# A change to a kernel

A Trainium2 kernel in Tile for eight cores. Each change is traced through the code before it is run; then its result is given, and at the end why.

## The inputs

From the reference program:

~~~python
D_MODEL = 1024
BATCH = 1
SEQ = 1024
DEPTH = 1
PLE_DIM = 256
N_DIFF_HEADS = 8
DIFF_HEAD_DIM = 64
DIFF_V_DIM = 2 * DIFF_HEAD_DIM
N_RET_HEADS = 4
RET_KEY_DIM = 128
RET_VAL_DIM = 2 * RET_KEY_DIM
D_FF = 4 * D_MODEL
Q_BLOCK = 128
RET_CHUNK = 128
EPS = 1e-6
DIFF_QK_W = N_DIFF_HEADS * 2 * DIFF_HEAD_DIM
DIFF_V_W = N_DIFF_HEADS * DIFF_V_DIM
RET_QK_W = N_RET_HEADS * RET_KEY_DIM
RET_V_W = N_RET_HEADS * RET_VAL_DIM
IN_SPLITS = (DIFF_QK_W, DIFF_QK_W, DIFF_V_W,
             RET_QK_W, RET_QK_W, RET_V_W, RET_V_W,
             D_MODEL, D_MODEL)
D_IN = sum(IN_SPLITS)
kernel_name = "hybrid_diffattn_retention_gated_block"
_drawn_inputs = setup_float32
def setup_float32(seed: int = 0) -> dict:
    key = jax.random.key(0)
    ks = jax.random.split(key, 24)
    f32 = jnp.float32
    nrm = lambda k, shape, s: (jax.random.normal(k, shape, f32) * s)
    gain = lambda k, shape: 1.0 + 0.02 * jax.random.normal(k, shape, f32)
    L = DEPTH
    return {
        "x": nrm(ks[0], (BATCH, SEQ, D_MODEL), 1.0),
        "p": nrm(ks[1], (DEPTH, BATCH, SEQ, PLE_DIM), 1.0),
        "g_mix": gain(ks[2], (L, D_MODEL)),
        "w_in": nrm(ks[3], (L, D_MODEL, D_IN), D_MODEL ** -0.5),
        "lam_q1": nrm(ks[4], (L, DIFF_HEAD_DIM), 0.1),
        "lam_k1": nrm(ks[5], (L, DIFF_HEAD_DIM), 0.1),
        "lam_q2": nrm(ks[6], (L, DIFF_HEAD_DIM), 0.1),
        "lam_k2": nrm(ks[7], (L, DIFF_HEAD_DIM), 0.1),
        "g_diff_sub": gain(ks[8], (L, DIFF_V_DIM)),
        "g_ret_sub": gain(ks[9], (L, N_RET_HEADS, RET_VAL_DIM)),
        "w_branch_diff": nrm(ks[10], (L, DIFF_V_W, D_MODEL), DIFF_V_W ** -0.5),
        "w_branch_ret": nrm(ks[11], (L, RET_V_W, D_MODEL), RET_V_W ** -0.5),
        "w_out": nrm(ks[12], (L, D_MODEL, D_MODEL), D_MODEL ** -0.5),
        "g_mlp": gain(ks[13], (L, D_MODEL)),
        "w_ff1": nrm(ks[14], (L, D_MODEL, D_FF), D_MODEL ** -0.5),
        "w_ff2": nrm(ks[15], (L, D_FF, D_MODEL), D_FF ** -0.5),
        "g_ple": gain(ks[16], (L, D_MODEL)),
        "w_ple_gate": nrm(ks[17], (L, D_MODEL, D_MODEL), D_MODEL ** -0.5),
        "w_ple": nrm(ks[18], (L, PLE_DIM, D_MODEL), PLE_DIM ** -0.5),
        "g_final": gain(ks[19], (D_MODEL,)),
    }
def setup_float32(seed=0):
    import zlib
    import numpy as np
    out = dict(_drawn_inputs(seed))
    spreads = {}
    factors = {'g_mix': 2.93,
     'lam_k1': 4.391,
     'lam_q2': 4.605,
     'g_diff_sub': 178.721,
     'g_ret_sub': 75.953,
     'g_mlp': 10.022,
     'g_ple': 200.0,
     'g_final': 22.994,
     'p': 8.0,
     'w_ple_gate': 8.0,
     'w_ple': 8.0}
    for name, (base, spread) in spreads.items():
        noise = np.random.default_rng([zlib.crc32(name.encode()), seed]).standard_normal(out[name].shape)
        drawn = base * np.exp(spread * noise) if base else spread * noise
        out[name] = __import__('jax').numpy.asarray(drawn.astype(out[name].dtype))
    for name, factor in factors.items():
        out[name] = (out[name] * factor).astype(out[name].dtype)
    return out
def setup_inputs():
    return {k: jnp.asarray(v).astype(jnp.bfloat16) for k, v in setup_float32(0).items()}
~~~

## The kernel

This version passes the check below.

~~~python
import numpy as np
import concourse.bass as bass
import concourse.tile as tile
from concourse import mybir
F32 = mybir.dt.float32
F16 = mybir.dt.float16
BF16 = mybir.dt.bfloat16
ACT = mybir.ActivationFunctionType
ALU = mybir.AluOpType
GROUPS = [list(range(8))]
EPS = 1e-6
P = 128
NT = 8
def input_shard_spec():
    return {}
def _tables():
    f = np.float64
    ident = np.eye(P, dtype=np.float16)
    q = np.arange(P)[:, None].astype(f)
    u = np.arange(1024)[None, :].astype(f)
    bias = np.zeros((8, P, 1024), np.float16)
    for h in range(8):
        slope = 2.0 ** (-(h + 1))
        dist = q + 896 - u
        bias[h] = np.where(dist >= 0, -slope * dist, -60000.0).astype(np.float16)
    m = np.arange(P).astype(f)
    dm = np.zeros((8, P, P), np.float16)
    cst = np.zeros((8, P, 4), np.float32)
    for c in range(8):
        g = np.log(1.0 - 2.0 ** (-5.0 - (c // 2)))
        dm[c] = np.where(m[None, :] >= m[:, None], np.exp(-g * (m[:, None] + 1)), 0.0)
        cst[c, :, 0] = np.exp(g * (P - 1 - m))
        cst[c, :, 1] = np.exp(g * (m + 1))
        cst[c, :, 2] = np.exp(g * P)
    return ident, bias, dm, cst
def kernel(tc, ins, outs):
    nc = tc.nc
    out = outs[0]
    ident_np, bias_np, dm_np, cst_np = _tables()
    ident_d = nc.inline_tensor(ident_np, name="ident_tab")
    bias_d = nc.inline_tensor(bias_np, name="bias_tab")
    dm_d = nc.inline_tensor(dm_np, name="dm_tab")
    cst_d = nc.inline_tensor(cst_np, name="cst_tab")
    pid = nc.sync.partition_id()
    w_in = ins["w_in"]
    from contextlib import ExitStack
    with ExitStack() as st:
        const = st.enter_context(tc.sbuf_pool(name="const", bufs=1))
        ring = st.enter_context(tc.sbuf_pool(name="ring", bufs=7))
        work = st.enter_context(tc.sbuf_pool(name="work", bufs=2))
        attn_stack = ExitStack()
        small = st.enter_context(tc.sbuf_pool(name="small", bufs=4))
        attn = attn_stack.enter_context(tc.sbuf_pool(name="attn", bufs=1))
        big = st.enter_context(tc.psum_pool(name="big", bufs=2))
        mm = st.enter_context(tc.psum_pool(name="mm", bufs=4))
        def wtile(dt=BF16):
            return ring.tile([P, NT, 1024], dt, name="w", tag="w")
        def load_w(src, cols=None):
            t = wtile()
            nc.sync.dma_start(out=t[:], in_=src.rearrange("(k p) c -> p k c", p=P))
            return t
        ident = const.tile([P, P], F16, name="ident")
        nc.sync.dma_start(out=ident[:], in_=ident_d[:, :])
        gmix = attn.tile([P, 1024], BF16, name="gmix")
        nc.sync.dma_start(out=gmix[:], in_=ins["g_mix"][0, :].partition_broadcast(P))
        xs = []
        for t in range(NT):
            xt = work.tile([P, 1024], BF16, name="xt", tag="xt", bufs=2)
            nc.sync.dma_start(out=xt[:], in_=ins["x"][0, t * P:(t + 1) * P, :])
            xs.append(xt)
        def w_sec(dst, off):
            nc.sync.dma_start(
                out=dst, in_=w_in[0, :, bass.ds(off, P)].rearrange("(k p) c -> p k c", p=P)
            )
        wa = wtile()
        head = pid // 2
        odd = pid % 2
        w_sec(wa[:, :, 0:128], pid * 128)
        w_sec(wa[:, :, 128:256], pid * 128 + 1024)
        w_sec(wa[:, :, 256:384], head * 128 + 3072)
        w_sec(wa[:, :, 384:512], head * 128 + 3584)
        w_sec(wa[:, :, 512:640], pid * 128 + 2048)
        w_sec(wa[:, :, 640:768], pid * 128 + 4096)
        w_sec(wa[:, :, 768:896], head * 256 + odd * (-128) + 4224)
        w_sec(wa[:, :, 896:1024], pid * 128 + 5120)
        biasT = attn.tile([P, 1024], F16, name="biasT")
        nc.sync.dma_start(out=biasT[:], in_=bias_d[bass.ds(pid, 1), :, :].rearrange("o p f -> p (o f)"))
        dmT = attn.tile([P, P], F16, name="dmT")
        nc.sync.dma_start(out=dmT[:], in_=dm_d[bass.ds(pid, 1), :, :].rearrange("o p f -> p (o f)"))
        cst = const.tile([P, 4], F32, name="cst")
        nc.sync.dma_start(out=cst[:], in_=cst_d[bass.ds(pid, 1), :, :].rearrange("o p f -> p (o f)"))
        kdec, qdec, cdec = cst[:, 0:1], cst[:, 1:2], cst[:, 2:3]
        lamt = const.tile([P, 4, 64], BF16, name="lamt")
        for j, n in enumerate(("lam_q1", "lam_k1", "lam_q2", "lam_k2")):
            nc.sync.dma_start(out=lamt[:, j, :], in_=ins[n][0, :].partition_broadcast(P))
        gcol = const.tile([P, 2], BF16, name="gcol")
        nc.sync.dma_start(out=gcol[:, 0:1], in_=ins["g_diff_sub"][0, :].rearrange("(p o) -> p o", o=1))
        nc.sync.dma_start(
            out=gcol[:, 1:2],
            in_=ins["g_ret_sub"].rearrange("l h v -> (l h v)")[bass.ds(pid * 128, 128)].rearrange("(p o) -> p o", o=1),
        )
        xown = const.tile([P, 1024], BF16, name="xown")
        nc.sync.dma_start(out=xown[:], in_=ins["x"][0, bass.ds(pid * 128, 128), :])
        pown = const.tile([P, 256], BF16, name="pown")
        nc.sync.dma_start(out=pown[:], in_=ins["p"][0, 0, bass.ds(pid * 128, 128), :])
        wga = load_w(w_in[0, :, 6144:7168])
        wgr = load_w(w_in[0, :, 7168:8192])
        wbr = load_w(ins["w_branch_ret"][0, :, :])
        wbd = load_w(ins["w_branch_diff"][0, :, :])
        wpl = const.tile([P, 2, 1024], BF16, name="wpl")
        nc.sync.dma_start(out=wpl[:], in_=ins["w_ple"][0, :, :].rearrange("(k p) c -> p k c", p=P))
        gbc = {}
        for n in ("g_mlp", "g_ple"):
            gbc[n] = const.tile([P, 1024], BF16, name=n)
            nc.sync.dma_start(out=gbc[n][:], in_=ins[n][0, :].partition_broadcast(P))
        gbc["g_final"] = const.tile([P, 1024], BF16, name="g_final")
        nc.sync.dma_start(out=gbc["g_final"][:], in_=ins["g_final"][:].partition_broadcast(P))
        mhalf = const.tile([P, 1], F32, name="mhalf")
        nc.vector.memset(mhalf[:], -0.5)
        gc32 = const.tile([P, 2], F32, name="gc32")
        nc.vector.tensor_scalar(gc32[:, 0:1], gcol[:, 0:1], 0.8, None, ALU.mult)
        nc.vector.tensor_copy(gc32[:, 1:2], gcol[:, 1:2])
        lprod = const.tile([P, 2, 64], F32, name="lprod")
        lsum = const.tile([P, 2], F32, name="lsum")
        for j in range(2):
            nc.vector.tensor_tensor(lprod[:, j, :], lamt[:, 2 * j, :], lamt[:, 2 * j + 1, :], ALU.mult)
        nc.vector.reduce_sum(lsum[:], lprod[:], axis=mybir.AxisListType.X)
        lexp = const.tile([P, 2], F32, name="lexp")
        nc.scalar.activation(lexp[:], lsum[:], ACT.Exp)
        neglam = const.tile([P, 1], F32, name="neglam")
        nc.vector.scalar_tensor_tensor(neglam[:], lexp[:, 1:2], -0.2, lexp[:, 0:1], ALU.add, ALU.subtract)
        def rstd_of(ss, n, name):
            r = small.tile([P, 1], F32, name=name)
            nc.vector.tensor_scalar(r[:], ss, 1.0 / n, EPS, ALU.mult, ALU.add)
            nc.gpsimd.tensor_tensor(r[:], r[:], mhalf[:], ALU.pow)
            return r
        hT = wtile(F16)
        def transpose8(dst, src):
            pt = mm.tile([P, NT, P], F16, name="pt", tag="mm")
            for k in range(NT):
                nc.tensor.transpose(pt[:, k, :], src[:, k * P:(k + 1) * P], ident[:])
            nc.scalar.copy(dst[:, 0:4], pt[:, 0:4])
            nc.vector.tensor_copy(dst[:, 4:8], pt[:, 4:8])
        for t in range(NT):
            sq = work.tile([P, 1024], BF16, name="sq", tag="sq", bufs=1)
            ss = small.tile([P, 1], F32, name="ss")
            nc.scalar.activation(sq[:], xs[t][:], ACT.Square, accum_out=ss[:])
            r = rstd_of(ss[:], 1024, "r")
            h = work.tile([P, 1024], F16, name="h", tag="h")
            nc.vector.scalar_tensor_tensor(h[:], xs[t][:], r[:], gmix[:], ALU.mult, ALU.mult)
            transpose8(hT[:, :, t * P:(t + 1) * P], h)
        pidv = nc.vector.partition_id()
        hown = const.tile([P, NT, P], F16, name="hown")
        nc.vector.tensor_copy(hown[:], hT[:, :, bass.ds(pidv * 128, 128)])
        qz = attn.tile([P, 2, 1024], F16, name="qz")
        nc.gpsimd.memset(qz[64:128, 0, :], 0.0)
        nc.gpsimd.memset(qz[0:64, 1, :], 0.0)
        kT = attn.tile([P, 1024], F16, name="kT")
        qrT = attn.tile([P, 1024], F16, name="qrT")
        krT = attn.tile([P, 1024], F16, name="krT")
        vv = attn.tile([P, NT, P], F16, name="vv")
        vr = attn.tile([P, NT, 256], F16, name="vr")
        sil = attn.tile([P, NT, P], F16, name="sil")
        def projT(j, c):
            ps = mm.tile([P, 512], F32, name="ps", tag="mm")
            for k in range(NT):
                nc.tensor.matmul(ps[:], wa[:, k, j * P:(j + 1) * P], hT[:, k, c * 512:(c + 1) * 512],
                                 start=(k == 0), stop=(k == NT - 1))
            return ps
        for c in range(2):
            cs = slice(c * 512, (c + 1) * 512)
            ps = projT(2, c)
            nc.scalar.copy(qrT[:, cs], ps[:])
            ps = projT(3, c)
            nc.scalar.activation(krT[:, cs], ps[:], ACT.Copy, scale=float(128 ** -0.5))
            for t in range(c * 4, c * 4 + 4):
                ps = mm.tile([P, 512], F32, name="ps", tag="mm")
                for k in range(NT):
                    nc.tensor.matmul(ps[:], hT[:, k, t * P:(t + 1) * P], wa[:, k, 512:1024],
                                     start=(k == 0), stop=(k == NT - 1))
                nc.scalar.copy(vv[:, t, :], ps[:, 0:128])
                nc.vector.tensor_copy(vr[:, t, :], ps[:, 128:384])
                th = attn.tile([P, P], F32, name="th", tag="th", bufs=2)
                nc.scalar.activation(th[:], ps[:, 384:512], ACT.Tanh, scale=0.5)
                nc.vector.tensor_scalar(th[:], th[:], 0.5, 0.5, ALU.mult, ALU.add)
                nc.vector.tensor_tensor(sil[:, t, :], ps[:, 384:512], th[:], ALU.mult)
            ps = projT(0, c)
            nc.scalar.activation(qz[0:64, 0, cs], ps[0:64, :], ACT.Copy, scale=0.125)
            nc.vector.tensor_scalar(qz[64:128, 1, cs], ps[64:128, :], 0.125, None, ALU.mult)
            ps = projT(1, c)
            nc.vector.tensor_copy(kT[:, cs], ps[:])
        yrT = attn.tile([P, NT, P], F16, name="yrT")
        yrA = const.tile([P, NT, P], F16, name="yrA")
        R = attn.tile([P, 256], F32, name="R")
        for i in range(NT):
            cs = slice(i * P, (i + 1) * P)
            ps = mm.tile([P, P], F32, name="ps", tag="mm")
            nc.tensor.matmul(ps[:], krT[:, cs], qrT[:, cs], start=True, stop=True)
            s16 = attn.tile([P, P], F16, name="s16", tag="s16", bufs=2)
            nc.vector.tensor_tensor(s16[:], ps[:], dmT[:], ALU.mult)
            po = mm.tile([P, 256], F32, name="po", tag="mm")
            nc.tensor.matmul(po[:], s16[:], vr[:, i, :], start=True, stop=(i == 0))
            if i > 0:
                nc.tensor.matmul(po[:], qrT[:, cs], R16[:], start=False, stop=True)
            if i < NT - 1:
                pk = mm.tile([P, P], F16, name="pk", tag="mm")
                nc.tensor.transpose(pk[:], krT[:, cs], ident[:])
                kd = attn.tile([P, P], F16, name="kd", tag="kd", bufs=2)
                nc.scalar.activation(kd[:], pk[:], ACT.Copy, scale=kdec)
                pr = mm.tile([P, 256], F32, name="pr", tag="mm")
                nc.tensor.matmul(pr[:], kd[:], vr[:, i, :], start=True, stop=True)
                if i == 0:
                    nc.vector.tensor_copy(R[:], pr[:])
                else:
                    nc.vector.scalar_tensor_tensor(R[:], R[:], cdec, pr[:], ALU.mult, ALU.add)
                R16 = attn.tile([P, 256], F16, name="R16", tag="R16", bufs=2)
                nc.gpsimd.tensor_copy(R16[:], R[:])
            sq2 = attn.tile([P, 256], F32, name="sq2", tag="sq2", bufs=2)
            ss = small.tile([P, 1], F32, name="ss")
            nc.scalar.activation(sq2[:], po[:], ACT.Square, scale=qdec, accum_out=ss[:])
            r = rstd_of(ss[:], 256, "r")
            nc.vector.tensor_tensor(r[:], r[:], qdec, ALU.mult)
            y16 = attn.tile([P, P], F16, name="y16", tag="y16", bufs=2)
            nc.vector.scalar_tensor_tensor(y16[:], po[:, 0:128], r[:], sil[:, i, :], ALU.mult, ALU.mult)
            pt = mm.tile([P, P], F16, name="pt2", tag="mm")
            nc.tensor.transpose(pt[:], y16[:], ident[:])
            nc.scalar.activation(yrT[:, i, :], pt[:], ACT.Copy, scale=gc32[:, 1:2])
        def a2a(dst, src):
            with tc.collective(replica_groups=GROUPS, shared_outs=[dst[:]], sems=1) as cc:
                (recv,) = cc.sems
                inc = cc.remote_dma_broadcast_einops(dst[:], src[:], remote_sem=recv, rearrange="R p S f -> S p R f")
                cc.wait_inc(recv, inc, acquire=[dst[:]])
        a2a(yrA, yrT)
        yaT = attn.tile([P, NT, P], F16, name="yaT")
        yaA = const.tile([P, NT, P], F16, name="yaA")
        for i in range(NT):
            n = (i + 1) * P
            l2 = small.tile([P, 2], F32, name="l2")
            pexp = []
            for c in range(2):
                sc = big.tile([P, 1024], F32, name="sc", tag="big")
                for n0 in range(0, n, 512):
                    n1 = min(n, n0 + 512)
                    nc.tensor.matmul(sc[:, n0:n1], qz[:, c, i * P:(i + 1) * P], kT[:, n0:n1], start=True, stop=True)
                mx = small.tile([P, 1], F32, name="mx")
                nc.vector.tensor_tensor_reduce(
                    out=sc[:, :n], in0=sc[:, :n], in1=biasT[:, 1024 - n:], scale=-1.0, scalar=3.0e38,
                    op0=ALU.add, op1=ALU.min, accum_out=mx[:])
                pe = attn.tile([P, 1024], F16, name="pe", tag="pe", bufs=4)
                nc.scalar.activation(pe[:, :n], sc[:, :n], ACT.Exp, scale=-1.0, bias=mx[:], accum_out=l2[:, c:c + 1])
                pexp.append(pe)
            rec = small.tile([P, 2], F32, name="rec")
            nc.vector.reciprocal(rec[:], l2[:])
            dg = attn.tile([P, 2, P], F16, name="dg", tag="dg", bufs=2)
            nc.vector.tensor_scalar(dg[:, 0, :], ident[:], rec[:, 0:1], None, ALU.mult)
            nc.vector.tensor_scalar(dg[:, 1, :], ident[:], rec[:, 1:2], neglam[:], ALU.mult, ALU.mult)
            aT = attn.tile([P, NT, P], F16, name="aT", tag="aT", bufs=2)
            for g in range(0, i + 1, 4):
                g1 = min(i + 1, g + 4)
                pa = mm.tile([P, 4, P], F32, name="pa", tag="mm")
                for k in range(g, g1):
                    for c in range(2):
                        nc.tensor.matmul(pa[:, k - g, :], pexp[c][:, k * P:(k + 1) * P], dg[:, c, :],
                                         start=(c == 0), stop=(c == 1))
                nc.any.tensor_copy(aT[:, g:g1, :], pa[:, 0:g1 - g, :])
            po = mm.tile([P, P], F32, name="po", tag="mm")
            for k in range(i + 1):
                nc.tensor.matmul(po[:], aT[:, k, :], vv[:, k, :], start=(k == 0), stop=(k == i))
            sq2 = attn.tile([P, 256], F32, name="sq2", tag="sq2", bufs=2)
            ss = small.tile([P, 1], F32, name="ss")
            nc.scalar.activation(sq2[:, 0:128], po[:], ACT.Square, accum_out=ss[:])
            r = rstd_of(ss[:], 128, "r")
            y16 = attn.tile([P, P], F16, name="y16", tag="y16", bufs=2)
            nc.vector.tensor_scalar(y16[:], po[:], r[:], None, ALU.mult)
            pt = mm.tile([P, P], F16, name="pt2", tag="mm")
            nc.tensor.transpose(pt[:], y16[:], ident[:])
            nc.scalar.activation(yaT[:, i, :], pt[:], ACT.Copy, scale=gc32[:, 0:1])
        a2a(yaA, yaT)
        attn_stack.close()
        late = st.enter_context(tc.sbuf_pool(name="late", bufs=1, reuse_waits="tile"))
        def rowmm(lhs, w, half, nk=NT):
            ps = mm.tile([P, 512], F32, name="ps", tag="mm")
            for k in range(nk):
                nc.tensor.matmul(ps[:], lhs[:, k, :], w[:, k, half * 512:(half + 1) * 512],
                                 start=(k == 0), stop=(k == nk - 1))
            return ps
        sg = const.tile([P, 2, 1024], F16, name="sg")
        for j, w in enumerate((wga, wgr)):
            for hf in range(2):
                ps = rowmm(hown, w, hf)
                d = sg[:, j, hf * 512:(hf + 1) * 512]
                nc.scalar.activation(d, ps[:], ACT.Tanh, scale=0.5)
                nc.vector.tensor_scalar(d, d, 0.5, 0.5, ALU.mult, ALU.add)
        pp = const.tile([P, 1024], F32, name="pp")
        p16 = const.tile([P, 256], F16, name="p16")
        nc.vector.tensor_copy(p16[:], pown[:])
        ppt = mm.tile([P, 2, P], F16, name="ppt", tag="mm")
        for k in range(2):
            nc.tensor.transpose(ppt[:, k, :], p16[:, k * P:(k + 1) * P], ident[:])
        pT = const.tile([P, 2, P], F16, name="pT")
        nc.vector.tensor_copy(pT[:], ppt[:])
        for hf in range(2):
            ps = rowmm(pT, wpl, hf, nk=2)
            nc.scalar.copy(pp[:, hf * 512:(hf + 1) * 512], ps[:])
        wo = load_w(ins["w_out"][0, :, :])
        wf1 = [load_w(ins["w_ff1"][0, :, j * 1024:(j + 1) * 1024]) for j in range(4)]
        wf2 = [load_w(ins["w_ff2"][0, j * 1024:(j + 1) * 1024, :]) for j in range(4)]
        wpg = load_w(ins["w_ple_gate"][0, :, :])
        mixed = late.tile([P, 1024], F32, name="mixed")
        for hf in range(2):
            s = slice(hf * 512, (hf + 1) * 512)
            ps = rowmm(yrA, wbr, hf)
            nc.vector.tensor_tensor(mixed[:, s], ps[:], sg[:, 1, s], ALU.mult)
        m16 = late.tile([P, 1024], F16, name="m16")
        for hf in range(2):
            s = slice(hf * 512, (hf + 1) * 512)
            ps = rowmm(yaA, wbd, hf)
            tmp = late.tile([P, 512], F32, name="tmp", tag="tmp", bufs=2)
            nc.vector.tensor_tensor(tmp[:], ps[:], sg[:, 0, s], ALU.mult)
            nc.vector.tensor_tensor(m16[:, s], tmp[:], mixed[:, s], ALU.add)
        rowT = late.tile([P, NT, P], F16, name="rowT")
        transpose8(rowT, m16)
        x1 = late.tile([P, 1024], F32, name="x1")
        for hf in range(2):
            s = slice(hf * 512, (hf + 1) * 512)
            ps = rowmm(rowT, wo, hf)
            nc.vector.tensor_tensor(x1[:, s], ps[:], xown[:, s], ALU.add)
        def norm_rows(dst, src, g):
            sq = work.tile([P, 1024], BF16, name="sq", tag="sq", bufs=1)
            ss = small.tile([P, 1], F32, name="ss")
            nc.scalar.activation(sq[:], src[:], ACT.Square, accum_out=ss[:])
            r = rstd_of(ss[:], 1024, "r")
            nc.vector.scalar_tensor_tensor(dst[:], src[:], r[:], gbc[g][:], ALU.mult, ALU.mult)
        h2 = work.tile([P, 1024], F16, name="h", tag="h")
        norm_rows(h2, x1, "g_mlp")
        h2T = late.tile([P, NT, P], F16, name="h2T")
        transpose8(h2T, h2)
        fT = late.tile([P, 32, P], F16, name="fT")
        for b in range(8):
            ps = mm.tile([P, 4, P], F32, name="ps", tag="mm")
            for j in range(4):
                f = b * 4 + j
                for k in range(NT):
                    nc.tensor.matmul(ps[:, j, :], wf1[f // 8][:, k, (f % 8) * P:(f % 8 + 1) * P], h2T[:, k, :],
                                     start=(k == 0), stop=(k == NT - 1))
            rl = late.tile([P, 4, P], F32, name="rl", tag="rl", bufs=2)
            nc.scalar.activation(rl[:], ps[:], ACT.Relu)
            nc.vector.tensor_tensor(fT[:, b * 4:b * 4 + 4, :], rl[:], rl[:], ALU.mult)
        x2 = late.tile([P, 1024], F32, name="x2")
        px = big.tile([P, 2, 512], F32, name="px", tag="big")
        for f in range(32):
            for hf in range(2):
                nc.tensor.matmul(px[:, hf, :], fT[:, f, :], wf2[f // 8][:, f % 8, hf * 512:(hf + 1) * 512],
                                 start=(f == 0), stop=(f == 31))
        for hf in range(2):
            s = slice(hf * 512, (hf + 1) * 512)
            nc.vector.tensor_tensor(x2[:, s], px[:, hf, :], x1[:, s], ALU.add)
        h3 = work.tile([P, 1024], F16, name="h", tag="h")
        norm_rows(h3, x2, "g_ple")
        h3T = late.tile([P, NT, P], F16, name="h3T")
        transpose8(h3T, h3)
        x3 = late.tile([P, 1024], F32, name="x3")
        for hf in range(2):
            s = slice(hf * 512, (hf + 1) * 512)
            ps = rowmm(h3T, wpg, hf)
            gt = late.tile([P, 512], F32, name="tmp", tag="tmp", bufs=2)
            nc.scalar.activation(gt[:], ps[:], ACT.Tanh, scale=0.5)
            nc.vector.tensor_scalar(gt[:], gt[:], 0.5, 0.5, ALU.mult, ALU.add)
            nc.vector.tensor_tensor(gt[:], gt[:], pp[:, s], ALU.mult)
            nc.vector.tensor_tensor(x3[:, s], gt[:], x2[:, s], ALU.add)
        yo = late.tile([P, 1024], BF16, name="yo")
        norm_rows(yo, x3, "g_final")
        every = ring.tile([P, NT, 1024], BF16, name="every", tag="w")
        with tc.collective(replica_groups=GROUPS, shared_outs=[every[:]], sems=1) as cc:
            (recv,) = cc.sems
            inc = cc.remote_dma_broadcast_einops(every[:], yo[:], remote_sem=recv, repeat="R p f -> S p R f")
            cc.wait_inc(recv, inc, acquire=[every[:]])
        nc.sync.dma_start(out=out[0].rearrange("(r p) f -> p r f", p=P), in_=every[:])
~~~

## The check

Each version is built for the chip and then run in the instruction-level simulator with its race detector on. The run must end, and the outputs must be finite and agree with the reference within bounds. A version can fail by a data race, a semaphore race, a deadlock, NaN or inf, wrong values, a read of memory that it has not written, or a refusal by the build. The simulator fills memory that was never written with NaN and refuses most reads of bytes that still belong to an earlier tile. Tile gives a tile its slot at its first write; tiles of one tag take their slots in the order in which the code first writes them, while other ready work may be reordered; a deadlock over slots is found when the kernel is built. The race detector takes semaphore waits and drains, with what follows from them, as order. Queue order serves between TensorE's matmuls and transposes, except in the row-tile case below; on another engine it does not order a compute instruction's write after an earlier compute instruction's read, whatever the distance. It also counts as data races, when nothing orders them, two engines on one PSUM bank and 32-partition quadrant, reads included; two matmuls from different row tiles of one tiling mode into one bank and quadrant; and two Pool instructions in which different Q7 cores both read or both write the same 16 partitions, the cores being counted from each operand's start partition. A wait on an engine's compute instruction covers its earlier compute instructions. Most reads of SBUF or PSUM bytes last written under another tensor's name are refused, padding included.

## Change 1, to the kernel above

~~~diff
--- before.py
+++ after.py
@@ -1,4 +1,5 @@
 import numpy as np
+from contextlib import ExitStack
 import concourse.bass as bass
 import concourse.tile as tile
 from concourse import mybir
@@ -43,152 +44,232 @@
     cst_d = nc.inline_tensor(cst_np, name="cst_tab")
     pid = nc.sync.partition_id()
     w_in = ins["w_in"]
-    from contextlib import ExitStack
     with ExitStack() as st:
         const = st.enter_context(tc.sbuf_pool(name="const", bufs=1))
-        ring = st.enter_context(tc.sbuf_pool(name="ring", bufs=7))
+        ring = st.enter_context(tc.sbuf_pool(name="ring", bufs=13))
         work = st.enter_context(tc.sbuf_pool(name="work", bufs=2))
+        small = st.enter_context(tc.sbuf_pool(name="small", bufs=4))
         attn_stack = ExitStack()
-        small = st.enter_context(tc.sbuf_pool(name="small", bufs=4))
         attn = attn_stack.enter_context(tc.sbuf_pool(name="attn", bufs=1))
         big = st.enter_context(tc.psum_pool(name="big", bufs=2))
-        mm = st.enter_context(tc.psum_pool(name="mm", bufs=4))
-        def wtile(dt=BF16):
-            return ring.tile([P, NT, 1024], dt, name="w", tag="w")
-        def load_w(src, cols=None):
-            t = wtile()
-            nc.sync.dma_start(out=t[:], in_=src.rearrange("(k p) c -> p k c", p=P))
-            return t
-        ident = const.tile([P, P], F16, name="ident")
-        nc.sync.dma_start(out=ident[:], in_=ident_d[:, :])
-        gmix = attn.tile([P, 1024], BF16, name="gmix")
-        nc.sync.dma_start(out=gmix[:], in_=ins["g_mix"][0, :].partition_broadcast(P))
-        xs = []
-        for t in range(NT):
-            xt = work.tile([P, 1024], BF16, name="xt", tag="xt", bufs=2)
-            nc.sync.dma_start(out=xt[:], in_=ins["x"][0, t * P:(t + 1) * P, :])
-            xs.append(xt)
+        mm = st.enter_context(tc.psum_pool(name="mm", bufs=2))
+        at = st.enter_context(tc.psum_pool(name="at", bufs=2))
+        def slot(shape, dt=BF16):
+            return ring.tile(shape, dt, name="w", tag="w")
+        def load_cols(src):
+            r = []
+            for j in range(src.shape[1] // 512):
+                t = slot([P, NT, 512])
+                nc.sync.dma_start(out=t[:], in_=src[:, j * 512:(j + 1) * 512].rearrange("(k p) c -> p k c", p=P))
+                r.append(t)
+            return r
+        def load_rows(src):
+            r = []
+            for j in range(src.shape[0] // 512):
+                t = slot([P, 4, 1024])
+                nc.sync.dma_start(out=t[:], in_=src[j * 512:(j + 1) * 512, :].rearrange("(k p) c -> p k c", p=P))
+                r.append(t)
+            return r
         def w_sec(dst, off):
             nc.sync.dma_start(
                 out=dst, in_=w_in[0, :, bass.ds(off, P)].rearrange("(k p) c -> p k c", p=P)
             )
-        wa = wtile()
         head = pid // 2
         odd = pid % 2
-        w_sec(wa[:, :, 0:128], pid * 128)
-        w_sec(wa[:, :, 128:256], pid * 128 + 1024)
-        w_sec(wa[:, :, 256:384], head * 128 + 3072)
-        w_sec(wa[:, :, 384:512], head * 128 + 3584)
-        w_sec(wa[:, :, 512:640], pid * 128 + 2048)
-        w_sec(wa[:, :, 640:768], pid * 128 + 4096)
-        w_sec(wa[:, :, 768:896], head * 256 + odd * (-128) + 4224)
-        w_sec(wa[:, :, 896:1024], pid * 128 + 5120)
+        ident = const.tile([P, P], F16, name="ident")
+        gmix = attn.tile([P, 1024], BF16, name="gmix")
+        xs = [slot([P, 4, 1024]) for _ in range(2)]
+        def load_x(t):
+            nc.sync.dma_start(out=xs[t // 4][:, t % 4, :], in_=ins["x"][0, t * P:(t + 1) * P, :])
+        load_x(0)
+        nc.sync.dma_start(out=ident[:], in_=ident_d[:, :])
+        nc.sync.dma_start(out=gmix[:], in_=ins["g_mix"][0, :].partition_broadcast(P))
+        for t in range(1, 4):
+            load_x(t)
+        wq = slot([P, NT, 384])
+        w_sec(wq[:, :, 0:128], pid * 128)
+        w_sec(wq[:, :, 128:256], pid * 128 + 1024)
+        for t in range(4, 8):
+            load_x(t)
+        w_sec(wq[:, :, 256:384], pid * 128 + 2048)
         biasT = attn.tile([P, 1024], F16, name="biasT")
         nc.sync.dma_start(out=biasT[:], in_=bias_d[bass.ds(pid, 1), :, :].rearrange("o p f -> p (o f)"))
+        lamt = const.tile([P, 4, 64], BF16, name="lamt")
+        for j, n in enumerate(("lam_q1", "lam_k1", "lam_q2", "lam_k2")):
+            nc.sync.dma_start(out=lamt[:, j, :], in_=ins[n][0, :].partition_broadcast(P))
+        wr = slot([P, NT, 256])
+        w_sec(wr[:, :, 0:128], head * 128 + 3072)
+        w_sec(wr[:, :, 128:256], head * 128 + 3584)
+        wv = slot([P, NT, 384])
+        w_sec(wv[:, :, 0:128], pid * 128 + 4096)
+        w_sec(wv[:, :, 128:256], head * 256 + odd * (-128) + 4224)
+        w_sec(wv[:, :, 256:384], pid * 128 + 5120)
         dmT = attn.tile([P, P], F16, name="dmT")
         nc.sync.dma_start(out=dmT[:], in_=dm_d[bass.ds(pid, 1), :, :].rearrange("o p f -> p (o f)"))
         cst = const.tile([P, 4], F32, name="cst")
         nc.sync.dma_start(out=cst[:], in_=cst_d[bass.ds(pid, 1), :, :].rearrange("o p f -> p (o f)"))
         kdec, qdec, cdec = cst[:, 0:1], cst[:, 1:2], cst[:, 2:3]
-        lamt = const.tile([P, 4, 64], BF16, name="lamt")
-        for j, n in enumerate(("lam_q1", "lam_k1", "lam_q2", "lam_k2")):
-            nc.sync.dma_start(out=lamt[:, j, :], in_=ins[n][0, :].partition_broadcast(P))
         gcol = const.tile([P, 2], BF16, name="gcol")
         nc.sync.dma_start(out=gcol[:, 0:1], in_=ins["g_diff_sub"][0, :].rearrange("(p o) -> p o", o=1))
         nc.sync.dma_start(
             out=gcol[:, 1:2],
             in_=ins["g_ret_sub"].rearrange("l h v -> (l h v)")[bass.ds(pid * 128, 128)].rearrange("(p o) -> p o", o=1),
         )
+        hT = [ring.tile([P, NT, 512], F16, name="hT", tag="hT", bufs=2) for _ in range(2)]
         xown = const.tile([P, 1024], BF16, name="xown")
         nc.sync.dma_start(out=xown[:], in_=ins["x"][0, bass.ds(pid * 128, 128), :])
         pown = const.tile([P, 256], BF16, name="pown")
         nc.sync.dma_start(out=pown[:], in_=ins["p"][0, 0, bass.ds(pid * 128, 128), :])
-        wga = load_w(w_in[0, :, 6144:7168])
-        wgr = load_w(w_in[0, :, 7168:8192])
-        wbr = load_w(ins["w_branch_ret"][0, :, :])
-        wbd = load_w(ins["w_branch_diff"][0, :, :])
+        wga = load_cols(w_in[0, :, 6144:7168])
+        wgr = load_cols(w_in[0, :, 7168:8192])
         wpl = const.tile([P, 2, 1024], BF16, name="wpl")
         nc.sync.dma_start(out=wpl[:], in_=ins["w_ple"][0, :, :].rearrange("(k p) c -> p k c", p=P))
+        wbr = load_cols(ins["w_branch_ret"][0, :, :])
+        wbd = load_cols(ins["w_branch_diff"][0, :, :])
         gbc = {}
-        for n in ("g_mlp", "g_ple"):
+        for n in ("g_mlp", "g_ple", "g_final"):
             gbc[n] = const.tile([P, 1024], BF16, name=n)
-            nc.sync.dma_start(out=gbc[n][:], in_=ins[n][0, :].partition_broadcast(P))
-        gbc["g_final"] = const.tile([P, 1024], BF16, name="g_final")
-        nc.sync.dma_start(out=gbc["g_final"][:], in_=ins["g_final"][:].partition_broadcast(P))
+            src = ins[n][:] if n == "g_final" else ins[n][0, :]
+            nc.sync.dma_start(out=gbc[n][:], in_=src.partition_broadcast(P))
+        wo = load_cols(ins["w_out"][0, :, :])
+        wf1 = load_cols(ins["w_ff1"][0, :, :])
+        wf2 = load_rows(ins["w_ff2"][0, :, :])
+        wpg = load_cols(ins["w_ple_gate"][0, :, :])
         mhalf = const.tile([P, 1], F32, name="mhalf")
         nc.vector.memset(mhalf[:], -0.5)
         gc32 = const.tile([P, 2], F32, name="gc32")
-        nc.vector.tensor_scalar(gc32[:, 0:1], gcol[:, 0:1], 0.8, None, ALU.mult)
-        nc.vector.tensor_copy(gc32[:, 1:2], gcol[:, 1:2])
         lprod = const.tile([P, 2, 64], F32, name="lprod")
         lsum = const.tile([P, 2], F32, name="lsum")
-        for j in range(2):
-            nc.vector.tensor_tensor(lprod[:, j, :], lamt[:, 2 * j, :], lamt[:, 2 * j + 1, :], ALU.mult)
-        nc.vector.reduce_sum(lsum[:], lprod[:], axis=mybir.AxisListType.X)
         lexp = const.tile([P, 2], F32, name="lexp")
-        nc.scalar.activation(lexp[:], lsum[:], ACT.Exp)
         neglam = const.tile([P, 1], F32, name="neglam")
-        nc.vector.scalar_tensor_tensor(neglam[:], lexp[:, 1:2], -0.2, lexp[:, 0:1], ALU.add, ALU.subtract)
         def rstd_of(ss, n, name):
             r = small.tile([P, 1], F32, name=name)
             nc.vector.tensor_scalar(r[:], ss, 1.0 / n, EPS, ALU.mult, ALU.add)
             nc.gpsimd.tensor_tensor(r[:], r[:], mhalf[:], ALU.pow)
             return r
-        hT = wtile(F16)
         def transpose8(dst, src):
-            pt = mm.tile([P, NT, P], F16, name="pt", tag="mm")
+            pt = at.tile([P, NT, P], F16, name="pt", tag="at")
             for k in range(NT):
                 nc.tensor.transpose(pt[:, k, :], src[:, k * P:(k + 1) * P], ident[:])
             nc.scalar.copy(dst[:, 0:4], pt[:, 0:4])
             nc.vector.tensor_copy(dst[:, 4:8], pt[:, 4:8])
-        for t in range(NT):
-            sq = work.tile([P, 1024], BF16, name="sq", tag="sq", bufs=1)
-            ss = small.tile([P, 1], F32, name="ss")
-            nc.scalar.activation(sq[:], xs[t][:], ACT.Square, accum_out=ss[:])
-            r = rstd_of(ss[:], 1024, "r")
-            h = work.tile([P, 1024], F16, name="h", tag="h")
-            nc.vector.scalar_tensor_tensor(h[:], xs[t][:], r[:], gmix[:], ALU.mult, ALU.mult)
-            transpose8(hT[:, :, t * P:(t + 1) * P], h)
-        pidv = nc.vector.partition_id()
-        hown = const.tile([P, NT, P], F16, name="hown")
-        nc.vector.tensor_copy(hown[:], hT[:, :, bass.ds(pidv * 128, 128)])
         qz = attn.tile([P, 2, 1024], F16, name="qz")
         nc.gpsimd.memset(qz[64:128, 0, :], 0.0)
         nc.gpsimd.memset(qz[0:64, 1, :], 0.0)
         kT = attn.tile([P, 1024], F16, name="kT")
+        vv = attn.tile([P, NT, P], F16, name="vv")
         qrT = attn.tile([P, 1024], F16, name="qrT")
         krT = attn.tile([P, 1024], F16, name="krT")
-        vv = attn.tile([P, NT, P], F16, name="vv")
         vr = attn.tile([P, NT, 256], F16, name="vr")
         sil = attn.tile([P, NT, P], F16, name="sil")
-        def projT(j, c):
+        def projT(w, j, c):
             ps = mm.tile([P, 512], F32, name="ps", tag="mm")
             for k in range(NT):
-                nc.tensor.matmul(ps[:], wa[:, k, j * P:(j + 1) * P], hT[:, k, c * 512:(c + 1) * 512],
+                nc.tensor.matmul(ps[:], w[:, k, j * P:(j + 1) * P], hT[c][:, k, :],
                                  start=(k == 0), stop=(k == NT - 1))
             return ps
         for c in range(2):
             cs = slice(c * 512, (c + 1) * 512)
-            ps = projT(2, c)
+            for t in range(c * 4, c * 4 + 4):
+                xt = xs[c][:, t % 4, :]
+                sq = work.tile([P, 1024], BF16, name="sq", tag="sq", bufs=1)
+                ss = small.tile([P, 1], F32, name="ss")
+                nc.scalar.activation(sq[:], xt, ACT.Square, accum_out=ss[:])
+                r = rstd_of(ss[:], 1024, "r")
+                h = work.tile([P, 1024], F16, name="h", tag="h")
+                nc.vector.scalar_tensor_tensor(h[:], xt, r[:], gmix[:], ALU.mult, ALU.mult)
+                transpose8(hT[c][:, :, (t % 4) * P:(t % 4 + 1) * P], h)
+            ps = projT(wq, 0, c)
+            nc.scalar.activation(qz[0:64, 0, cs], ps[0:64, :], ACT.Copy, scale=0.125)
+            nc.vector.tensor_scalar(qz[64:128, 1, cs], ps[64:128, :], 0.125, None, ALU.mult)
+            ps = projT(wq, 1, c)
+            nc.scalar.copy(kT[:, cs], ps[:])
+            ps = mm.tile([P, 4, P], F32, name="ps", tag="mm")
+            for t in range(4):
+                for k in range(NT):
+                    nc.tensor.matmul(ps[:, t, :], hT[c][:, k, t * P:(t + 1) * P], wq[:, k, 256:384],
+                                     start=(k == 0), stop=(k == NT - 1))
+            nc.vector.tensor_copy(vv[:, c * 4:c * 4 + 4, :], ps[:])
+        hown = const.tile([P, NT, P], F16, name="hown")
+        nc.vector.tensor_scalar(gc32[:, 0:1], gcol[:, 0:1], 0.8, None, ALU.mult)
+        nc.vector.tensor_copy(gc32[:, 1:2], gcol[:, 1:2])
+        for j in range(2):
+            nc.vector.tensor_tensor(lprod[:, j, :], lamt[:, 2 * j, :], lamt[:, 2 * j + 1, :], ALU.mult)
+        nc.vector.reduce_sum(lsum[:], lprod[:], axis=mybir.AxisListType.X)
+        nc.scalar.activation(lexp[:], lsum[:], ACT.Exp)
+        nc.vector.scalar_tensor_tensor(neglam[:], lexp[:, 1:2], -0.2, lexp[:, 0:1], ALU.add, ALU.subtract)
+        yaT = attn.tile([P, NT, P], F16, name="yaT")
+        yaA = const.tile([P, NT, P], F16, name="yaA")
+        def att_scores(i):
+            n = (i + 1) * P
+            l2 = small.tile([P, 2], F32, name="l2")
+            pexp = []
+            for c in range(2):
+                sc = big.tile([P, 1024], F32, name="sc", tag="big")
+                for n0 in range(0, n, 512):
+                    n1 = min(n, n0 + 512)
+                    nc.tensor.matmul(sc[:, n0:n1], qz[:, c, i * P:(i + 1) * P], kT[:, n0:n1], start=True, stop=True)
+                mx = small.tile([P, 1], F32, name="mx")
+                nc.vector.tensor_tensor_reduce(
+                    out=sc[:, :n], in0=sc[:, :n], in1=biasT[:, 1024 - n:], scale=-1.0, scalar=3.0e38,
+                    op0=ALU.add, op1=ALU.min, accum_out=mx[:])
+                pe = attn.tile([P, 1024], F16, name="pe", tag="pe", bufs=4)
+                nc.scalar.activation(pe[:, :n], sc[:, :n], ACT.Exp, scale=-1.0, bias=mx[:], accum_out=l2[:, c:c + 1])
+                pexp.append(pe)
+            return pexp, l2
+        def att_out(i, pexp, l2):
+            n = (i + 1) * P
+            rec = small.tile([P, 2], F32, name="rec")
+            nc.vector.reciprocal(rec[:], l2[:])
+            p0, p1 = pexp
+            nc.vector.tensor_scalar(p0[:, :n], p0[:, :n], rec[:, 0:1], None, ALU.mult)
+            nc.vector.tensor_scalar(p1[:, :n], p1[:, :n], rec[:, 1:2], neglam[:], ALU.mult, ALU.mult)
+            nc.vector.tensor_tensor(p0[:, :n], p0[:, :n], p1[:, :n], ALU.add)
+            aT = attn.tile([P, NT, P], F16, name="aT", tag="aT", bufs=2)
+            pa = at.tile([P, NT, P], F16, name="pa", tag="at")
+            for k in range(i + 1):
+                nc.tensor.transpose(pa[:, k, :], p0[:, k * P:(k + 1) * P], ident[:])
+            nc.scalar.copy(aT[:, 0:i + 1, :], pa[:, 0:i + 1, :])
+            po = at.tile([P, P], F32, name="po", tag="at")
+            for k in range(i + 1):
+                nc.tensor.matmul(po[:], aT[:, k, :], vv[:, k, :], start=(k == 0), stop=(k == i))
+            sq2 = attn.tile([P, 256], F32, name="sq2", tag="sq2", bufs=2)
+            ss = small.tile([P, 1], F32, name="ss")
+            nc.scalar.activation(sq2[:, 0:128], po[:], ACT.Square, accum_out=ss[:])
+            r = rstd_of(ss[:], 128, "r")
+            y16 = attn.tile([P, P], F16, name="y16", tag="y16", bufs=2)
+            nc.vector.tensor_scalar(y16[:], po[:], r[:], None, ALU.mult)
+            pt = at.tile([P, P], F16, name="pt2", tag="at")
+            nc.tensor.transpose(pt[:], y16[:], ident[:])
+            nc.scalar.activation(yaT[:, i, :], pt[:], ACT.Copy, scale=gc32[:, 0:1])
+        prev = None
+        for i in range(NT):
+            cur = att_scores(i)
+            if prev is not None:
+                att_out(i - 1, *prev)
+            prev = cur
+        att_out(NT - 1, *prev)
+        def a2a(dst, src):
+            with tc.collective(replica_groups=GROUPS, shared_outs=[dst[:]], sems=1) as cc:
+                (recv,) = cc.sems
+                inc = cc.remote_dma_broadcast_einops(dst[:], src[:], remote_sem=recv, rearrange="R p S f -> S p R f")
+                cc.wait_inc(recv, inc, acquire=[dst[:]])
+        for c in range(2):
+            cs = slice(c * 512, (c + 1) * 512)
+            ps = projT(wr, 0, c)
             nc.scalar.copy(qrT[:, cs], ps[:])
-            ps = projT(3, c)
+            ps = projT(wr, 1, c)
             nc.scalar.activation(krT[:, cs], ps[:], ACT.Copy, scale=float(128 ** -0.5))
             for t in range(c * 4, c * 4 + 4):
                 ps = mm.tile([P, 512], F32, name="ps", tag="mm")
                 for k in range(NT):
-                    nc.tensor.matmul(ps[:], hT[:, k, t * P:(t + 1) * P], wa[:, k, 512:1024],
+                    nc.tensor.matmul(ps[:, 0:384], hT[c][:, k, (t % 4) * P:(t % 4 + 1) * P], wv[:, k, :],
                                      start=(k == 0), stop=(k == NT - 1))
-                nc.scalar.copy(vv[:, t, :], ps[:, 0:128])
-                nc.vector.tensor_copy(vr[:, t, :], ps[:, 128:384])
+                nc.scalar.copy(vr[:, t, :], ps[:, 0:256])
                 th = attn.tile([P, P], F32, name="th", tag="th", bufs=2)
-                nc.scalar.activation(th[:], ps[:, 384:512], ACT.Tanh, scale=0.5)
+                nc.scalar.activation(th[:], ps[:, 256:384], ACT.Tanh, scale=0.5)
                 nc.vector.tensor_scalar(th[:], th[:], 0.5, 0.5, ALU.mult, ALU.add)
-                nc.vector.tensor_tensor(sil[:, t, :], ps[:, 384:512], th[:], ALU.mult)
-            ps = projT(0, c)
-            nc.scalar.activation(qz[0:64, 0, cs], ps[0:64, :], ACT.Copy, scale=0.125)
-            nc.vector.tensor_scalar(qz[64:128, 1, cs], ps[64:128, :], 0.125, None, ALU.mult)
-            ps = projT(1, c)
-            nc.vector.tensor_copy(kT[:, cs], ps[:])
+                nc.vector.tensor_tensor(sil[:, t, :], ps[:, 256:384], th[:], ALU.mult)
         yrT = attn.tile([P, NT, P], F16, name="yrT")
         yrA = const.tile([P, NT, P], F16, name="yrA")
         R = attn.tile([P, 256], F32, name="R")
@@ -225,64 +306,17 @@
             pt = mm.tile([P, P], F16, name="pt2", tag="mm")
             nc.tensor.transpose(pt[:], y16[:], ident[:])
             nc.scalar.activation(yrT[:, i, :], pt[:], ACT.Copy, scale=gc32[:, 1:2])
-        def a2a(dst, src):
-            with tc.collective(replica_groups=GROUPS, shared_outs=[dst[:]], sems=1) as cc:
-                (recv,) = cc.sems
-                inc = cc.remote_dma_broadcast_einops(dst[:], src[:], remote_sem=recv, rearrange="R p S f -> S p R f")
-                cc.wait_inc(recv, inc, acquire=[dst[:]])
-        a2a(yrA, yrT)
-        yaT = attn.tile([P, NT, P], F16, name="yaT")
-        yaA = const.tile([P, NT, P], F16, name="yaA")
-        for i in range(NT):
-            n = (i + 1) * P
-            l2 = small.tile([P, 2], F32, name="l2")
-            pexp = []
-            for c in range(2):
-                sc = big.tile([P, 1024], F32, name="sc", tag="big")
-                for n0 in range(0, n, 512):
-                    n1 = min(n, n0 + 512)
-                    nc.tensor.matmul(sc[:, n0:n1], qz[:, c, i * P:(i + 1) * P], kT[:, n0:n1], start=True, stop=True)
-                mx = small.tile([P, 1], F32, name="mx")
-                nc.vector.tensor_tensor_reduce(
-                    out=sc[:, :n], in0=sc[:, :n], in1=biasT[:, 1024 - n:], scale=-1.0, scalar=3.0e38,
-                    op0=ALU.add, op1=ALU.min, accum_out=mx[:])
-                pe = attn.tile([P, 1024], F16, name="pe", tag="pe", bufs=4)
-                nc.scalar.activation(pe[:, :n], sc[:, :n], ACT.Exp, scale=-1.0, bias=mx[:], accum_out=l2[:, c:c + 1])
-                pexp.append(pe)
-            rec = small.tile([P, 2], F32, name="rec")
-            nc.vector.reciprocal(rec[:], l2[:])
-            dg = attn.tile([P, 2, P], F16, name="dg", tag="dg", bufs=2)
-            nc.vector.tensor_scalar(dg[:, 0, :], ident[:], rec[:, 0:1], None, ALU.mult)
-            nc.vector.tensor_scalar(dg[:, 1, :], ident[:], rec[:, 1:2], neglam[:], ALU.mult, ALU.mult)
-            aT = attn.tile([P, NT, P], F16, name="aT", tag="aT", bufs=2)
-            for g in range(0, i + 1, 4):
-                g1 = min(i + 1, g + 4)
-                pa = mm.tile([P, 4, P], F32, name="pa", tag="mm")
-                for k in range(g, g1):
-                    for c in range(2):
-                        nc.tensor.matmul(pa[:, k - g, :], pexp[c][:, k * P:(k + 1) * P], dg[:, c, :],
-                                         start=(c == 0), stop=(c == 1))
-                nc.any.tensor_copy(aT[:, g:g1, :], pa[:, 0:g1 - g, :])
-            po = mm.tile([P, P], F32, name="po", tag="mm")
-            for k in range(i + 1):
-                nc.tensor.matmul(po[:], aT[:, k, :], vv[:, k, :], start=(k == 0), stop=(k == i))
-            sq2 = attn.tile([P, 256], F32, name="sq2", tag="sq2", bufs=2)
-            ss = small.tile([P, 1], F32, name="ss")
-            nc.scalar.activation(sq2[:, 0:128], po[:], ACT.Square, accum_out=ss[:])
-            r = rstd_of(ss[:], 128, "r")
-            y16 = attn.tile([P, P], F16, name="y16", tag="y16", bufs=2)
-            nc.vector.tensor_scalar(y16[:], po[:], r[:], None, ALU.mult)
-            pt = mm.tile([P, P], F16, name="pt2", tag="mm")
-            nc.tensor.transpose(pt[:], y16[:], ident[:])
-            nc.scalar.activation(yaT[:, i, :], pt[:], ACT.Copy, scale=gc32[:, 0:1])
-        a2a(yaA, yaT)
-        attn_stack.close()
-        late = st.enter_context(tc.sbuf_pool(name="late", bufs=1, reuse_waits="tile"))
-        def rowmm(lhs, w, half, nk=NT):
+        xo = work.tile([P, 1024], BF16, name="sq", tag="sq", bufs=1)
+        ss = small.tile([P, 1], F32, name="ss")
+        nc.scalar.activation(xo[:], xown[:], ACT.Square, accum_out=ss[:])
+        r = rstd_of(ss[:], 1024, "r")
+        h = work.tile([P, 1024], F16, name="h", tag="h")
+        nc.vector.scalar_tensor_tensor(h[:], xown[:], r[:], gmix[:], ALU.mult, ALU.mult)
+        transpose8(hown, h)
+        def rowmm(lhs, ws, half, nk=NT):
             ps = mm.tile([P, 512], F32, name="ps", tag="mm")
             for k in range(nk):
-                nc.tensor.matmul(ps[:], lhs[:, k, :], w[:, k, half * 512:(half + 1) * 512],
-                                 start=(k == 0), stop=(k == nk - 1))
+                nc.tensor.matmul(ps[:], lhs[:, k, :], ws[half][:, k, :], start=(k == 0), stop=(k == nk - 1))
             return ps
         sg = const.tile([P, 2, 1024], F16, name="sg")
         for j, w in enumerate((wga, wgr)):
@@ -300,23 +334,23 @@
         pT = const.tile([P, 2, P], F16, name="pT")
         nc.vector.tensor_copy(pT[:], ppt[:])
         for hf in range(2):
-            ps = rowmm(pT, wpl, hf, nk=2)
+            ps = rowmm(pT, [wpl[:, :, 0:512], wpl[:, :, 512:1024]], hf, nk=2)
             nc.scalar.copy(pp[:, hf * 512:(hf + 1) * 512], ps[:])
-        wo = load_w(ins["w_out"][0, :, :])
-        wf1 = [load_w(ins["w_ff1"][0, :, j * 1024:(j + 1) * 1024]) for j in range(4)]
-        wf2 = [load_w(ins["w_ff2"][0, j * 1024:(j + 1) * 1024, :]) for j in range(4)]
-        wpg = load_w(ins["w_ple_gate"][0, :, :])
+        a2a(yaA, yaT)
+        a2a(yrA, yrT)
+        attn_stack.close()
+        late = st.enter_context(tc.sbuf_pool(name="late", bufs=1, reuse_waits="tile"))
         mixed = late.tile([P, 1024], F32, name="mixed")
+        m16 = late.tile([P, 1024], F16, name="m16")
+        for hf in range(2):
+            s = slice(hf * 512, (hf + 1) * 512)
+            ps = rowmm(yaA, wbd, hf)
+            nc.vector.tensor_tensor(mixed[:, s], ps[:], sg[:, 0, s], ALU.mult)
         for hf in range(2):
             s = slice(hf * 512, (hf + 1) * 512)
             ps = rowmm(yrA, wbr, hf)
-            nc.vector.tensor_tensor(mixed[:, s], ps[:], sg[:, 1, s], ALU.mult)
-        m16 = late.tile([P, 1024], F16, name="m16")
-        for hf in range(2):
-            s = slice(hf * 512, (hf + 1) * 512)
-            ps = rowmm(yaA, wbd, hf)
             tmp = late.tile([P, 512], F32, name="tmp", tag="tmp", bufs=2)
-            nc.vector.tensor_tensor(tmp[:], ps[:], sg[:, 0, s], ALU.mult)
+            nc.vector.tensor_tensor(tmp[:], ps[:], sg[:, 1, s], ALU.mult)
             nc.vector.tensor_tensor(m16[:, s], tmp[:], mixed[:, s], ALU.add)
         rowT = late.tile([P, NT, P], F16, name="rowT")
         transpose8(rowT, m16)
@@ -339,9 +373,8 @@
         for b in range(8):
             ps = mm.tile([P, 4, P], F32, name="ps", tag="mm")
             for j in range(4):
-                f = b * 4 + j
                 for k in range(NT):
-                    nc.tensor.matmul(ps[:, j, :], wf1[f // 8][:, k, (f % 8) * P:(f % 8 + 1) * P], h2T[:, k, :],
+                    nc.tensor.matmul(ps[:, j, :], wf1[b][:, k, j * P:(j + 1) * P], h2T[:, k, :],
                                      start=(k == 0), stop=(k == NT - 1))
             rl = late.tile([P, 4, P], F32, name="rl", tag="rl", bufs=2)
             nc.scalar.activation(rl[:], ps[:], ACT.Relu)
@@ -350,7 +383,7 @@
         px = big.tile([P, 2, 512], F32, name="px", tag="big")
         for f in range(32):
             for hf in range(2):
-                nc.tensor.matmul(px[:, hf, :], fT[:, f, :], wf2[f // 8][:, f % 8, hf * 512:(hf + 1) * 512],
+                nc.tensor.matmul(px[:, hf, :], fT[:, f, :], wf2[f // 4][:, f % 4, hf * 512:(hf + 1) * 512],
                                  start=(f == 0), stop=(f == 31))
         for hf in range(2):
             s = slice(hf * 512, (hf + 1) * 512)
@@ -363,16 +396,18 @@
         for hf in range(2):
             s = slice(hf * 512, (hf + 1) * 512)
             ps = rowmm(h3T, wpg, hf)
-            gt = late.tile([P, 512], F32, name="tmp", tag="tmp", bufs=2)
+            gt = late.tile([P, 512], F32, name="gt", tag="tmp", bufs=2)
             nc.scalar.activation(gt[:], ps[:], ACT.Tanh, scale=0.5)
             nc.vector.tensor_scalar(gt[:], gt[:], 0.5, 0.5, ALU.mult, ALU.add)
             nc.vector.tensor_tensor(gt[:], gt[:], pp[:, s], ALU.mult)
             nc.vector.tensor_tensor(x3[:, s], gt[:], x2[:, s], ALU.add)
         yo = late.tile([P, 1024], BF16, name="yo")
         norm_rows(yo, x3, "g_final")
-        every = ring.tile([P, NT, 1024], BF16, name="every", tag="w")
-        with tc.collective(replica_groups=GROUPS, shared_outs=[every[:]], sems=1) as cc:
-            (recv,) = cc.sems
-            inc = cc.remote_dma_broadcast_einops(every[:], yo[:], remote_sem=recv, repeat="R p f -> S p R f")
-            cc.wait_inc(recv, inc, acquire=[every[:]])
-        nc.sync.dma_start(out=out[0].rearrange("(r p) f -> p r f", p=P), in_=every[:])
+        every = [ring.tile([P, NT, 512], BF16, name="every", tag="hT", bufs=2) for _ in range(2)]
+        with tc.collective(replica_groups=GROUPS, shared_outs=[e[:] for e in every], sems=2) as cc:
+            for hf in range(2):
+                inc = cc.remote_dma_broadcast_einops(
+                    every[hf][:], yo[:, hf * 512:(hf + 1) * 512], remote_sem=cc.sems[hf], repeat="R p f -> S p R f")
+                cc.wait_inc(cc.sems[hf], inc, acquire=[every[hf][:]])
+        for hf in range(2):
+            nc.sync.dma_start(out=out[0, :, hf * 512:(hf + 1) * 512].rearrange("(r p) f -> p r f", p=P), in_=every[hf][:])
~~~

### Trace

1. Hunks, in diff order.
 - Import of `ExitStack` moves to module level.
 - Pools: tag "w" goes from 7 slots of 16 KiB to 13 of 8 KiB; `small` opens earlier; `mm` shrinks from 4 PSUM banks to 2; a new pool `at` has 2.
 - Loads: `load_cols`/`load_rows` make half tiles; `wa` splits into `wq`, `wr`, `wv`; x goes into two `xs` tiles; all weights load before compute.
 - `hT` becomes two tiles under tag "hT", bufs=2. Norm and diff projections are merged per half.
 - Attention is pipelined as `att_scores(i)` then `att_out(i-1)`; `dg` is replaced by in-place scaling of `pe` and transposes.
 - Retention follows attention; `hown` is recomputed from `xown`; gates come before both a2a calls; the branch order is swapped.
 - `wf1`/`wf2` indices change; `every` becomes two tiles with two semaphores.

2. Space in SBUF, in bytes per partition.
 - Tag "w" is 13*8192 = 106496 and "hT" is 16384, so 122880.
 - `const` is about 29700: wpl 4096, gains 6144, sg 4096, pp 4096, xown, hown, yaA and yrA 8192, the rest about 3000.
 - `work` is 2048 + 2*2048 = 6144; `small` about 640.
 - `attn` is about 45824 (pe 8192; qz, vr and aT 4096 each; the others 2048 or less).
 - The total is about 205200 against about 208 KiB. `late` needs 43008 and fits in what `attn` frees.

 PSUM: `big` 2*2 banks, `mm` 2, `at` 2, so 8 exactly. `pt` and `pa`, [P,8,128] F16, are 2048 bytes, one bank each. It fits.

3. Do early loads deadlock on tag "w"? First writes run xs0, wq, xs1, wr, wv, wga x2, wgr x2, wbr x2, wbd x2: 13 tiles, all slots.
 - `wo` (2) and wf1[0] take what xs0, xs1 and wq release after the projection loop.
 - wf1[1..2] take wr and wv after the retention projections; wf1[3..6] take wga and wgr after `sg`.
 - wf1[7] and wf2[0..2] take wbd and wbr after the mixing.
 - wf2[3..4] take `wo` after `x1`; wf2[5..7] and wpg take wf1 slots after the ReLU loop.

 The consumer of wf1[7], the b=7 trip, comes after the mixing; wf2[5] is first read at f=20, after every wf1 read. No load needs a slot whose holder waits for that load.

4. Does a load placed in code ahead of its releasing readers block them? Other ready work may be reordered, and tag order is fixed. No later sync load feeds the norms: ident, gmix, biasT, lamt, wr, wv and the gains are all issued before `wo`. The collectives now follow in code some loads that are freed only after them (wf1[7] onwards). The printed lines give a2a data dependencies on yaT and yrT only; how `tc.collective` orders unrelated earlier loads is not shown. This remains the residual risk, without a cycle in view.

5. Slots of `mm` with two banks, in the retention loop. At i=0: ps takes one and is freed by `s16`; po the other; pk the first, freed by `kd`; pr follows, freed by the write of R; pt2 after `y16`. po is held until `y16`, which needs Square, `rstd_of` and `sil`, none of them needing pr. At i=3 po also reads `R16` from trip 2, already made. At i=7 pk and pr are absent. Even strict rotation gives no cycle, since po's release does not need pr.

6. Slots of `at` and `pe` in attention. `att_out` writes pa, po, pt2 in turn: pa is freed by the copy to aT, which po needs, and po by `y16`, which pt2 needs. For `pe`, bufs=4: scores(0) takes 2, scores(1) takes 2, and scores(2) needs those of trip 0, freed in `att_out(0)`, earlier in code. `l2` has at most two live of four. `att_out(7)` closes the pipeline. Attention never touches `mm`, so sharing sq2, y16, ss and r with retention makes no cross wait.

7. Are the in-place operations right? `p0` becomes p0*rec0; `p1` becomes p1*rec1*neglam; their sum goes to `p0`, all over `:n`, which the Exp wrote. Input and output coincide exactly, and the two pointer scalars rec and neglam share a dtype, F32, as the Trainium skill requires of two in one instruction. `neglam` is computed in code before the first `att_out`. The transpose of p0 by F16 ident gives F16 `pa`; `aT` and `vv` then multiply as before. Three F16 roundings per weight replace the rounding of dg and aT; each is about 2^-11 relative, and weights stay near 1 or below. No large drift follows.

8. PSUM accumulation. The vv bank takes four groups one after another, t=0 finishing its k=7 before t=1 starts. A start clears bits, not data, over the bank (the Trainium skill, PSUM), so finished columns survive. `ps[:, 0:384]` fits one bank. Readers on two engines, such as `nc.scalar.copy(vr[:, t, :], ps[:, 0:256])` and the VectorE `sil` product, share a bank; Tile's bank tracking serializes them. The new `pa` has one evacuating engine.

9. Indices. `wq` 0/128/256 hold q, k, v from pid*128, +1024, +2048; `wv` holds own half, other half (odd: head*256+4096) and gate, matching `ps[:, 0:256]` and `ps[:, 256:384]`. wf1[b] columns j*128 are b*512+j*128 = f*128. wf2[f//4][:, f%4] is row block f. `xs[c][:, t % 4, :]` matches load_x. `rowmm` takes `ws[half][:, k, :]`; wpl is passed as two slices. All agree.

10. `hown`: `xown` holds rows pid*128, the same norm with gmix, still inside `attn` before `attn_stack.close()`. Every byte is written by both halves of `transpose8(hown, h)`. The removed dynamic VectorE slice takes no needed wait with it.

11. Mixing: `mixed` uses yaA with sg[:,0], the second loop yrA with sg[:,1]; the sum is unchanged.

12. Final exchange: the two `every` tiles follow hT in tag "hT"; hT's last reads are the retention projections. Each half has its own semaphore, `cc.sems[hf]`, and its own `acquire`. Each core sends half 0, waits for half 0, then does half 1, so no core waits for something a peer sends only later. The output DMA reads each tile after its wait, and the halves cover all 1024 columns.

13. Weighing: no certain fault emerged. The riskiest access is the early write of late weights into reused "w" slots, whose readers lie beyond the collectives; the release chain of step 3 closes it, with the unseen collective ordering as remainder. A pass is forecast, with deadlock the likeliest alternative.

Verdict before the run: it passes the check (chance of passing: 80 in 100).

### Result

The version passed the check.

## Why change 1 passed

A near version deadlocked:

~~~text
concourse.bass_interp.DeadlockException: Deadlock detected!
Tile pt_291 (needed by I-292, InstMatmult from kernel.py::153) is waiting for a slot of tag 'at' of pool 'at' (bufs=2); all of that tag's slots are held by pt_253, pt_272.
Tile h_382 (needed by I-383, InstTensorScalarPtr from kernel.py::180) is waiting for a slot of tag 'h' (without tag= or offset=, a tile's tag is its name) of pool 'work' (bufs=2); all of that tag's slots are held by h_289, h_308.
[cut]
~~~

From that version to this one:

~~~diff
--- before.py
+++ after.py
@@ -47,5 +47,5 @@
     with ExitStack() as st:
         const = st.enter_context(tc.sbuf_pool(name="const", bufs=1))
-        ring = st.enter_context(tc.sbuf_pool(name="ring", bufs=15))
+        ring = st.enter_context(tc.sbuf_pool(name="ring", bufs=13))
         work = st.enter_context(tc.sbuf_pool(name="work", bufs=2))
         small = st.enter_context(tc.sbuf_pool(name="small", bufs=4))
@@ -116,5 +116,5 @@
             in_=ins["g_ret_sub"].rearrange("l h v -> (l h v)")[bass.ds(pid * 128, 128)].rearrange("(p o) -> p o", o=1),
         )
-        hT = [slot([P, NT, 512], F16) for _ in range(2)]
+        hT = [ring.tile([P, NT, 512], F16, name="hT", tag="hT", bufs=2) for _ in range(2)]
         xown = const.tile([P, 1024], BF16, name="xown")
         nc.sync.dma_start(out=xown[:], in_=ins["x"][0, bass.ds(pid * 128, 128), :])
@@ -404,5 +404,5 @@
         yo = late.tile([P, 1024], BF16, name="yo")
         norm_rows(yo, x3, "g_final")
-        every = [slot([P, NT, 512]) for _ in range(2)]
+        every = [ring.tile([P, NT, 512], BF16, name="every", tag="hT", bufs=2) for _ in range(2)]
         with tc.collective(replica_groups=GROUPS, shared_outs=[e[:] for e in every], sems=2) as cc:
             for hf in range(2):
~~~

The likeliest break is slot supply for `hT`. Thirty-three weight and x tiles carry tag "w", and the code writes all of them first, before `transpose8` makes the first write of `hT[0]`. Tiles of one tag are first written in code order. The line that keeps this right is `ring.tile([P, NT, 512], F16, name="hT", tag="hT", bufs=2)`: two slots that no weight load can take.

In the near version `hT` came from `slot(...)`, tag "w", so it queued as tile 34. The later weight loads ahead of it need slots that `wq`, `wr` and others give up only after projections, and those projections read `hT`.

The message fits. No copy into `hT` could run, so `pt_253` and `pt_272` kept both "at" slots and `pt_291` waited. `h_289` and `h_308`, likely the third and fourth normalised blocks, kept both "h" slots, so `h_382` waited. The wait on tag "w" is likely in the cut part. The rule is the checker's stated one on first writes; the slots held come from the message.

In this version the weights still queue, but each release in the chain comes from work that can run. The near build yields no program, so nothing of it reaches a chip.

The trace in hindsight. The forecast was right. Step 3 decided it: its chain of 13 slots and the following 20 tiles recounts correctly. It never named the separate "hT" tag as what lets the first releases happen; step 12 mentions that tag only for `every`.

Step 3, "xs0, xs1 and wq release after the projection loop", is false for x: `xs[0]` is last read by the norm at t=3, `xs[1]` at t=7, both inside the loop. Its "wf1 slots after the ReLU loop" is false in the same way: `wf1[b]` is last read in trip b of that loop.

Step 6, "makes no cross wait", is too strong: the retention's `sq2`, `y16`, `ss` and `r` queue behind attention's in their shared tags. That wait runs one way only, so it closes no cycle.

Step 12, "sends half 0, waits for half 0, then does half 1", is false: `cc.wait_inc` only declares a coming count and executes nothing by default; the later output DMA reading `every[hf]` waits.

Step 4 left the collective's ordering open; the pass settles that it makes no deadlock here.

To carry over. When loads are moved ahead of compute and share a ring tag, count in code order every tile first written before the compute's own tile. If that tile shares the tag, check that the releases ahead of it do not depend on it.
